# A change to a kernel

A Trainium2 kernel in Tile for eight cores. Each change is traced through the code before it is run; then its result is given, and at the end why.

## The inputs

From the reference program:

~~~python
D_MODEL = 1024
BATCH = 1
SEQ = 512
DEPTH = 2
GRID_W = 64
CTX_LEN = 256
MIX_WIDTH = D_MODEL
RET_WIDTH = MIX_WIDTH // 2
RET_HEADS = 8
RET_HEAD_DIM = RET_WIDTH // RET_HEADS
FOURIER_WIDTH = MIX_WIDTH // 4
FOURIER_GROUPS = 4
CONV_WIDTH = MIX_WIDTH // 4
CONV_GROUPS = 4
CHUNK = 128
ROPE_BASE = 10000.0
FFN_HIDDEN = ((8 * D_MODEL // 3 + 127) // 128) * 128
EPS = 1e-6
Q0 = 0
K0 = Q0 + RET_WIDTH
V0 = K0 + RET_WIDTH
G0 = V0 + RET_WIDTH
F0 = G0 + RET_WIDTH
CB0 = F0 + FOURIER_WIDTH
CC0 = CB0 + CONV_WIDTH
CH0 = CC0 + CONV_WIDTH
IN_WIDTH = CH0 + CONV_WIDTH
kernel_name = 'hybrid_retention_fourier_shortconv_dit'
_drawn_inputs = setup_float32
def setup_float32(seed: int = 0) -> dict:
    key = jax.random.key(0)
    ks = jax.random.split(key, 14)
    f32 = jnp.float32
    def nrm(k, shape, scale):
        return jax.random.normal(k, shape, f32) * scale
    base = np.log(2.0 ** (5.0 + np.arange(RET_HEADS)) - 1.0).astype(np.float32)
    return {
        'x': nrm(ks[0], (BATCH, SEQ, D_MODEL), 1.0),
        'c': nrm(ks[1], (BATCH, D_MODEL), 1.0),
        'ctx': nrm(ks[2], (BATCH, CTX_LEN, D_MODEL), 1.0),
        'c_ctx': nrm(ks[3], (D_MODEL,), 1.0),
        'w_mod': nrm(ks[4], (DEPTH, D_MODEL, 6 * D_MODEL), D_MODEL ** -0.5),
        'b_mod': nrm(ks[5], (DEPTH, 6 * D_MODEL), 0.02),
        'w_in': nrm(ks[6], (DEPTH, D_MODEL, IN_WIDTH), D_MODEL ** -0.5),
        'ret_decay_logit': jnp.asarray(base) + nrm(ks[7], (DEPTH, 2, RET_HEADS), 0.1),
        'mix_conv_w': nrm(ks[8], (DEPTH, 3, CONV_WIDTH), 3 ** -0.5),
        'w_out': nrm(ks[9], (DEPTH, MIX_WIDTH, D_MODEL), MIX_WIDTH ** -0.5),
        'ffn_w_up': nrm(ks[10], (DEPTH, D_MODEL, 2 * FFN_HIDDEN), D_MODEL ** -0.5),
        'ffn_conv_w': nrm(ks[11], (DEPTH, 3, 2 * FFN_HIDDEN), 3 ** -0.5),
        'ffn_w_down': nrm(ks[12], (DEPTH, FFN_HIDDEN, D_MODEL), FFN_HIDDEN ** -0.5),
        'final_norm_g': 1.0 + nrm(ks[13], (D_MODEL,), 0.05),
    }
def setup_float32(seed=0):
    import zlib
    import numpy as np
    out = dict(_drawn_inputs(seed))
    spreads = {}
    factors = {}
    for name, (base, spread) in spreads.items():
        noise = np.random.default_rng([zlib.crc32(name.encode()), seed]).standard_normal(out[name].shape)
        drawn = base * np.exp(spread * noise) if base else spread * noise
        out[name] = __import__('jax').numpy.asarray(drawn.astype(out[name].dtype))
    for name, factor in factors.items():
        out[name] = (out[name] * factor).astype(out[name].dtype)
    return out
def setup_inputs():
    return {k: jnp.asarray(v).astype(jnp.bfloat16) for k, v in setup_float32(0).items()}
~~~

## The kernel

This version passes the check below. Parts that the changes do not touch are left out, as marked.

~~~python
import numpy as np
import ml_dtypes
import concourse.bass as bass
from concourse import mybir
F32 = mybir.dt.float32
BF = mybir.dt.bfloat16
ALU = mybir.AluOpType
ACTF = mybir.ActivationFunctionType
AXES = ("core_a", "core_b", "hbm")
GROUPS = [list(range(8))]
EPS = 1e-6
HP = 352
PS = (128, 128, 96)
def input_shard_spec():
    return {
        "c": (None, AXES),
        "c_ctx": (AXES,),
        "w_mod": (None, AXES, None),
        "ret_decay_logit": (None, None, AXES),
        "mix_conv_w": (None, None, AXES),
        "ffn_w_down": (None, AXES, None),
    }
def _bf(a):
    return np.ascontiguousarray(a.astype(ml_dtypes.bfloat16))
def _tables():
# ... lines 26 to 40 left out
    cos = np.tile(np.cos(ang), (4, 1))
# ... lines 42 to 49 left out
def kernel(tc, ins, outs):
# ... lines 51 to 60 left out
    with contextlib.ExitStack() as es:
        es.enter_context(tc.manual_schedule(engines={ET.PE, ET.DVE, ET.Activation, ET.SP}))
        W = es.enter_context(tc.sbuf_pool(name="w", bufs=1))
        X = es.enter_context(tc.sbuf_pool(name="xch", bufs=1))
        T = es.enter_context(tc.sbuf_pool(name="tmp", bufs=2))
        PM = es.enter_context(tc.psum_pool(name="pm", bufs=4))
        PA = es.enter_context(tc.psum_pool(name="pa", bufs=2))
        PT = es.enter_context(tc.psum_pool(name="pt", bufs=1))
        PJ = es.enter_context(tc.psum_pool(name="pj", bufs=1))
        dma = nc.sync.dma_start
        V = nc.vector
        misc = W.tile([128, 256], BF, name="misc")
        cc_raw = W.tile([128, 2], BF, name="cc_raw")
        xnat = W.tile([128, 1024], BF, name="xnat")
        wmc = {}
        def load_wm(l, c):
            t = X.tile([128, 2048], BF, name=f"wm{l}{c}", tag="wm", bufs=3)
            dma(out=t[:], in_=ins["w_mod"][l, :, c * 2048:(c + 1) * 2048])
            wmc[l, c] = t
        brow = W.tile([96, 128], BF, name="brow")
        dl = W.tile([128, 4], BF, name="dl")
        cwrow = W.tile([6, 2, HP], BF, name="cwrow")
        grow = W.tile([8, 128], BF, name="grow")
        mcw = W.tile([128, 6], BF, name="mcw")
        rope = W.tile([128, 2, 512], BF, name="rope")
        dft = W.tile([128, 2, 4, 256], BF, name="dft")
        chd = W.tile([64, 64], BF, name="chd")
        wi = [W.tile([128, 8, 224], BF, name=f"wi{l}") for l in range(2)]
        wv = [W.tile([128, 8, 192], BF, name=f"wv{l}") for l in range(2)]
        wf = [W.tile([128, 8, 64], BF, name=f"wf{l}") for l in range(2)]
        wo = [W.tile([128, 1024], BF, name=f"wo{l}") for l in range(2)]
        wu = [W.tile([128, 8, 2, HP], BF, name=f"wu{l}") for l in range(2)]
        wd = [W.tile([128, 3, 1024], BF, name=f"wd{l}") for l in range(2)]
        def load_wi(l, part):
            src = ins["w_in"][l].rearrange("(k p) n -> p k n", p=128)
            if part == 0:
                for (w_, o, n, base) in ((wi, 0, 64, 0), (wi, 64, 64, 512)):
                    dma(out=w_[l][:, :, o:o + n], in_=src[:, :, bass.ds(pid * 64 + base, n)])
                for (o, base) in ((192, 2304), (128, 2560), (160, 2816)):
                    dma(out=wi[l][:, :, o:o + 32], in_=src[:, :, bass.ds(pid * 32 + base, 32)])
                return
            dma(out=wf[l][:], in_=src[:, :, bass.ds((pid // 2) * 64 + 2048, 64)])
            for (w_, o, n, base) in ((wv, 0, 64, 1024), (wv, 128, 64, 1536)):
                dma(out=w_[l][:, :, o:o + n], in_=src[:, :, bass.ds(pid * 64 + base, n)])
        def load_wo(l):
            dma(out=wo[l][0:64, :], in_=ins["w_out"][l, bass.ds(pid * 64, 64), :])
            dma(out=wo[l][96:128, :], in_=ins["w_out"][l, bass.ds(pid * 32 + 512, 32), :])
            dma(out=wo[l][64:96, :], in_=ins["w_out"][l, bass.ds(pid * 32 + 768, 32), :])
        def load_ffn(l, part):
            src = ins["ffn_w_up"][l].rearrange("(k p) n -> p k n", p=128)
            for k in range(0, 8, 4) if part == 0 else ():
                dma(out=wu[l][:, k:k + 4, 0, :], in_=src[:, k:k + 4, bass.ds(pid * HP, HP)])
                dma(out=wu[l][:, k:k + 4, 1, :], in_=src[:, k:k + 4, bass.ds(pid * HP + 2816, HP)])
            for k in range(3) if part else ():
                dma(out=wd[l][:PS[k], k, :], in_=ins["ffn_w_down"][l, 128 * k:128 * k + PS[k], :])
        nc.scalar.dma_start(out=cc_raw[:, 0:1], in_=ins["c"].rearrange("o p -> p o"))
        nc.scalar.dma_start(out=cc_raw[:, 1:2], in_=ins["c_ctx"].rearrange("(p o) -> p o", o=1))
# ... lines 118 to 127 left out
        perm = misc[:, 128:256]
        def ag(dst, src, pat, stream):
            with tc.collective(replica_groups=GROUPS, shared_outs=[dst], sems=1, stream=stream) as cc:
                (r,) = cc.sems
                inc = cc.remote_dma_broadcast_einops(dst, src, remote_sem=r, repeat=pat)
                cc.wait_inc(r, inc, acquire=[dst])
        def ag2(dst, src, stream):
            with tc.collective(replica_groups=GROUPS, shared_outs=[dst[:]], sems=1, stream=stream) as cc:
                (r,) = cc.sems
                inc = cc.remote_dma_broadcast_einops(dst[:], src, remote_sem=r, repeat="R (p f) c -> S (R p) f c",
                                                     sizes={"f": 2})
                cc.wait_inc(r, inc, acquire=[dst[:]])
        def a2a(dst, src, stream):
            with tc.collective(replica_groups=GROUPS, shared_outs=[dst], sems=1, stream=stream) as cc:
                (r,) = cc.sems
                inc = cc.remote_dma_broadcast_einops(dst, src, remote_sem=r, rearrange="R p S f -> S p R f")
                cc.wait_inc(r, inc, acquire=[dst])
        BN = "CAB"
        I32 = mybir.dt.int32
        C0, C1, C2 = 0.63541677, -0.04858394, 0.00166861
        SV = float(np.sqrt(C2 * 2.0 ** -64))
        QA = C1 * 2.0 ** -64 / SV
        QB = C0 * 2.0 ** -64
        pend = []
        def tick():
            if pend:
                pend.pop(0)()
        def drain():
            while pend:
                tick()
        def neg_rsqrt(src, n, rows=128):
            xe = T.tile([rows, n], F32, name="rq_x", tag=f"rq_x{n}")
            t = T.tile([rows, n], F32, name="rq_t", tag=f"rq_t{n}")
            w = T.tile([rows, n], F32, name="rq_w", tag=f"rq_w{n}")
            r = T.tile([rows, n], F32, name="rq_r", tag=f"rq_r{n}", bufs=3)
            V.tensor_scalar(out=xe[:], in0=src, scalar1=EPS, scalar2=None, op0=ALU.add)
            tick()
            V.tensor_scalar(out=t[:].bitcast(I32), in0=xe[:].bitcast(I32), scalar1=1, scalar2=-1,
                            op0=ALU.logical_shift_right, op1=ALU.bitwise_xor)
            tick()
            V.scalar_tensor_tensor(out=w[:], in0=t[:], scalar=2.0 ** -64, in1=t[:], op0=ALU.mult, op1=ALU.mult)
            tick()
            V.scalar_tensor_tensor(out=w[:], in0=w[:], scalar=SV * 2.0 ** -64, in1=xe[:], op0=ALU.mult, op1=ALU.mult)
            tick()
            V.scalar_tensor_tensor(out=w[:], in0=w[:], scalar=QA, in1=w[:], op0=ALU.add, op1=ALU.mult)
            tick()
            V.scalar_tensor_tensor(out=r[:], in0=w[:], scalar=QB, in1=t[:], op0=ALU.add, op1=ALU.mult)
            tick()
            return r
        epsb = W.tile([128, 1], F32, name="epsb")
        V.memset(epsb[:], EPS)
        def root(src, n, rows=128):
            r = T.tile([rows, n], F32, name="rt", tag=f"rt{n}", bufs=3)
            nc.scalar.activation(r[:], src, ACTF.Sqrt, bias=epsb[:rows])
            V.reciprocal(r[:], r[:])
            return r
        def preload(f):
            nc.scalar.activation(dmy[:], lnb[:] if f == ACTF.Silu else epsb[:], f)
        ones = W.tile([128, 128], BF, name="ones")
        V.memset(ones[:], 1.0 / 1024)
        nid = W.tile([128, 128], F32, name="nid")
        lnb = W.tile([128, 1], F32, name="lnb")
        V.memset(lnb[:], float(np.log(0.125)))
        warm_ = W.tile([128, 512], BF, name="warm")
        V.memset(warm_[:], 0.0)
        dmy = W.tile([128, 1], F32, name="dmy")
        nc.scalar.activation(dmy[:], lnb[:], ACTF.Silu)
        cs = W.tile([128, 2], BF, name="cs")
        nc.scalar.activation(cs[:], cc_raw[:], ACTF.Silu)
        pj = PJ.tile([128, 512], F32, name="pj")
        def warm(n):
            for _ in range(n):
                nc.tensor.matmul(pj[:], lhsT=warm_[:, 0:128], rhs=warm_[:], start=True, stop=True)
        nb = W.tile([128, 96], F32, name="nb")
        mod = [W.tile([128, 48, 2], F32, name=f"mod{l}") for l in range(2)]
        mrc = {}
        def mods_send(l, t0, t1, stream):
            n = t1 - t0
            pm_ = PT.tile([128, n, 2], F32, name="pmod", tag="pt")
            for j in range(n):
                nc.tensor.matmul(pm_[:, j, :], lhsT=wmc[l, (t0 + j) // 16][:, ((t0 + j) % 16) * 128:((t0 + j) % 16 + 1) * 128],
                                 rhs=cs[:], start=True, stop=True)
            snd = X.tile([128, n * 2], F32, name=f"ms{l}_{t0}")
            rcv = X.tile([128, 8, n * 2], F32, name=f"mr{n}", tag="mr")
            V.tensor_copy(snd[:], pm_[:].rearrange("p a b -> p (a b)"))
            ag(rcv[:], snd[:], "R p f -> S p R f", stream)
            mrc[l, t0] = rcv
        def mods_recv(l, t0, t1):
            n = t1 - t0
            m = mod[l][:, t0:t1, :]
            V.tensor_reduce(out=m.rearrange("p a b -> p (a b)"), in_=mrc[l, t0][:].rearrange("p r f -> p f r"),
                            axis=mybir.AxisListType.X, op=ALU.add)
            V.tensor_tensor(out=m, in0=nb[:, l * 48 + t0:l * 48 + t1].unsqueeze(2).to_broadcast([128, n, 2]), in1=m,
                            op=ALU.subtract)
        NU = 896
        dif = X.tile([128, NU], F32, name="dif")
        nc.gpsimd.iota(dif[:], pattern=[[1, NU]], base=-384, channel_multiplier=-1,
                       allow_small_or_imprecise_dtypes=True)
        Gm = [W.tile([128, NU], BF, name=f"G{l}") for l in range(2)]
        Gc = [W.tile([128, 640], BF, name=f"Gc{l}") for l in range(2)]
        def mask_a(l):
            a = X.tile([128, NU], F32, name="ma", bufs=2)
            nc.scalar.activation(a[:], dif[:], ACTF.Copy, scale=ld[:, 2 * l:2 * l + 1])
            return a
        def mask_e(l):
            lf, nlb = ld[:, 2 * l:2 * l + 1], nl[:, 2 * l + 1:2 * l + 2]
            e1 = X.tile([128, 640], BF, name="e1")
            e2 = X.tile([128, 640], BF, name="e2")
            nc.scalar.activation(e1[:], dif[:, 0:640], ACTF.Exp, bias=eb_[:, 2 * l:2 * l + 1], scale=lf)
            nc.scalar.activation(e2[:], dif[:, 0:640], ACTF.Exp, bias=eb_[:, 2 * l + 1:2 * l + 2], scale=nlb)
            nc.gpsimd.tensor_tensor(out=Gc[l][:], in0=e1[:], in1=e2[:], op=ALU.add)
        def mask_min(l, a):
            V.scalar_tensor_tensor(out=a[:], in0=dif[:], scalar=nl[:, 2 * l + 1:2 * l + 2], in1=a[:],
                                   op0=ALU.mult, op1=ALU.min)
        def mask_fin(l, a):
            nc.scalar.activation(Gm[l][:], a[:], ACTF.Exp, bias=lnb[:])
            V.scalar_tensor_tensor(out=Gm[l][:, 384:512], in0=ident, scalar=0.125, in1=Gm[l][:, 384:512],
                                   op0=ALU.mult, op1=ALU.add)
        z = W.tile([128, 4], F32, name="dz")
        za = W.tile([128, 4], F32, name="dza")
        ld = W.tile([128, 4], F32, name="ld")
        V.tensor_scalar(out=z[:], in0=dl[:], scalar1=0.0, scalar2=None, op0=ALU.min)
        V.scalar_tensor_tensor(out=za[:], in0=z[:], scalar=2.0, in1=dl[:], op0=ALU.mult, op1=ALU.subtract)
        nl = W.tile([128, 4], F32, name="nl")
        eb_ = W.tile([128, 4], F32, name="eb_")
        def decay_scalars():
            V.tensor_tensor(out=ld[:], in0=z[:], in1=za[:], op=ALU.subtract)
            V.tensor_scalar(out=nl[:], in0=ld[:], scalar1=-1.0, scalar2=None, op0=ALU.mult)
            for l in range(2):
                V.tensor_scalar(out=eb_[:, 2 * l:2 * l + 1], in0=ld[:, 2 * l:2 * l + 1], scalar1=512.0,
                                scalar2=lnb[:], op0=ALU.mult, op1=ALU.add)
                V.tensor_scalar(out=eb_[:, 2 * l + 1:2 * l + 2], in0=ld[:, 2 * l + 1:2 * l + 2], scalar1=256.0,
                                scalar2=lnb[:], op0=ALU.mult, op1=ALU.add)
        sqn = T.tile([96, 1024], BF, name="sqn", tag="xh", bufs=2)
        msn = T.tile([96, 1], F32, name="msn", bufs=1)
        preload(ACTF.Exp)
        nc.scalar.activation(sqn[:], xnat[0:96, :], ACTF.Square, scale=1.0 / 32, accum_out=msn[:])
        nc.scalar.activation(za[:], za[:], ACTF.Exp)
        nc.scalar.activation(za[:], za[:], ACTF.Ln, bias=1.0)
        preload(ACTF.Exp)
        rn = neg_rsqrt(msn[:], 1, 96)
        xh = T.tile([96, 1024], BF, name="xh", tag="xh", bufs=2)
        V.tensor_scalar(out=xh[:], in0=xnat[0:96, :], scalar1=rn[:], scalar2=None, op0=ALU.mult)
        mods_send(0, 0, 16, "M")
        decay_scalars()
        def bt(ap):
            return ap.unsqueeze(2).to_broadcast([128, 8, 32])
        def bk(ap):
            return ap.unsqueeze(1).to_broadcast([128, 8, 32])
        ptx = PM.tile([128, 8, 96], BF, name="ptx", tag="mm")
        for k in range(8):
            nc.tensor.transpose(ptx[:, k, :], xh[:, k * 128:(k + 1) * 128], ident[0:96, 0:96])
        xg = [None] * 3
        def send_x(b):
            hs = X.tile([128, 8, 32], BF, name=f"hs{b}")
            if b == 1:
                nc.scalar.copy(hs[:], ptx[:, :, 32 * b:32 * b + 32])
            else:
                V.tensor_copy(hs[:], ptx[:, :, 32 * b:32 * b + 32])
            hb = X.tile([128, 8, 8, 32], BF, name=f"h{b}")
            ag(hb[:], hs[:], "R p a b -> S p R a b", BN[b])
            xg[b] = hb
        send_x(0)
# ... lines 291 to 294 left out
        xall = W.tile([128, 3, 8, 32], F32, name="xall")
        xr = [xall[:, b] for b in range(3)]
        xrp = {}
        def load_xr_pe():
            p = PM.tile([128, 8, 96], BF, name="ptr", tag="mm")
            for k in range(8):
                nc.tensor.transpose(p[:, k, :], xnat[0:96, k * 128:(k + 1) * 128], ident[0:96, 0:96])
            xrp[0] = p
        def load_xr_out():
            V.tensor_copy(xall[:].rearrange("p b k t -> p k b t"), xrp[0][:].rearrange("p k (b t) -> p k b t", b=3))
        pb = PT.tile([128, 96], BF, name="pb", tag="pt")
        nc.tensor.transpose(pb[:], brow[:], ident[0:96, 0:96])
        V.tensor_scalar(out=nid[:], in0=ident, scalar1=-1.0, scalar2=None, op0=ALU.mult)
        V.tensor_scalar(out=nb[:], in0=pb[:], scalar1=-1.0, scalar2=None, op0=ALU.mult)
# ... lines 309 to 315 left out
        def prep_wi_a(l):
            wfT = T.tile([64, 8, 128], BF, name="wfT", tag="xh", bufs=2)
            p1 = PM.tile([64, 8, 128], BF, name="pwf", tag="mm")
            for k in range(8):
                nc.tensor.transpose(p1[:, k, :], wf[l][:, k, :], ident)
            V.tensor_copy(wfT[:], p1[:])
            wfT_[l] = wfT
        def prep_wi_b(l):
            p2 = PM.tile([128, 8, 64], F32, name="mm", tag="mm")
            for k in range(8):
                nc.tensor.matmul(p2[:, k, :], lhsT=wfT_[l][:, k, :], rhs=chd[:], start=True, stop=True)
            (V.tensor_copy if l else nc.scalar.copy)(wv[l][:, :, 64:128], p2[:])
        hbuf = {}
        psh = W.tile([128, 8, 2], F32, name="psh")
        def modulate(b, na=0, np_=0):
            s = 0 if b > 0 else 1
            hm = X.tile([128, 8, 256], BF, name=f"hm{b}", tag=f"rc{b}")
            for k in range(8):
# ... lines 334 to 337 left out
                else:
                    eng = nc.gpsimd if k >= 8 - na - np_ else V
                    eng.tensor_scalar(out=o_, in0=xg[b][:, :, k, :], scalar1=sc_, scalar2=mod[0][:, k, s:s + 1],
                                      op0=ALU.mult, op1=ALU.subtract)
            hbuf[b] = hm[:].rearrange("p k t -> p k t")
        def gate(ap):
            V.memset(ap, 0.0)
        def loads0():
            gate(rope[0:1, 0, 0:1])
            dma(out=rope[:], in_=rope_d[:, :, :])
            load_wm(0, 1)
            load_wm(0, 2)
            cwsrc = ins["ffn_conv_w"].rearrange("l t c -> (l t) c")
            dma(out=cwrow[:, 0, :], in_=cwsrc[:, bass.ds(pid * HP, HP)])
            dma(out=cwrow[:, 1, :], in_=cwsrc[:, bass.ds(pid * HP + 2816, HP)])
            dma(out=dft[:], in_=dft_d[:, :, :, :])
            load_wo(0)
        def loads0_ffn():
            gate(wu[0][0:1, 0, 0, 0:1])
            load_ffn(0, 0)
            load_ffn(0, 1)
        mcwf = W.tile([128, 6], F32, name="mcwf")
        dg = W.tile([128, 6, 32], BF, name="dg")
        def prep_dg():
            nc.gpsimd.tensor_copy(mcwf[0:32, :], mcw[0:32, :])
            for j in range(6):
                nc.gpsimd.tensor_scalar(out=dg[0:32, j, :], in0=ident[0:32, 0:32], scalar1=mcwf[0:32, j:j + 1],
                                        scalar2=None, op0=ALU.mult)
        rbuf, upre = {}, {}
        racc = {}
        def red_pre(b):
            ps = PA.tile([128, 8, 32], F32, name="psum_r", tag="pa")
            nc.tensor.matmul(ps[:].rearrange("p a b -> p (a b)"), lhsT=nid[:], rhs=xr[b].rearrange("p a b -> p (a b)"),
                             start=True, stop=False)
            racc[b] = ps
        def red_sum(b):
            pre = b in racc
            ps = racc.pop(b) if pre else PA.tile([128, 8, 32], F32, name="psum_r", tag="pa")
            for r in range(8):
                nc.tensor.matmul(ps[:].rearrange("p a b -> p (a b)"), lhsT=ident, rhs=rbuf[b][:, r, :],
                                 start=(r == 0 and not pre), stop=(r == 7))
            return ps, pre
        def red(b, mod_sc):
            s = 0 if b > 0 else 1
            ps, pre = red_sum(b)
            sq = T.tile([128, 8, 32], BF, name="sq", bufs=3)
            u = T.tile([128, 8, 32], F32, name="upre", bufs=3)
            if pre:
                nc.scalar.activation(sq[:], ps[:], ACTF.Square)
                V.tensor_tensor(out=u[:], in0=ps[:], in1=bt(mod_sc(s)), op=ALU.mult)
                upre[b] = (sq, u, ps)
                return
            V.tensor_tensor(out=xr[b], in0=xr[b], in1=ps[:], op=ALU.subtract)
            nc.scalar.activation(sq[:], xr[b], ACTF.Square)
            nc.gpsimd.tensor_tensor(out=u[:], in0=xr[b], in1=bt(mod_sc(s)), op=ALU.mult)
            upre[b] = (sq, u, None)
        def sc_of(l, which):
            o = 24 * which + 8
            return lambda s: mod[l][:, o:o + 8, s]
        def nrm(b, l, which):
            s = 0 if b > 0 else 1
            sq, u, acc = upre[b]
            ps = PT.tile([128, 32], F32, name="pn", tag="pt")
            for k in range(8):
                nc.tensor.matmul(ps[:], lhsT=ones[:], rhs=sq[:, k, :], start=(k == 0), stop=(k == 7))
            if acc is not None:
                rs = root(ps[:], 32)
                nc.scalar.mul(xr[b], acc[:], -1.0)
            else:
                rs = neg_rsqrt(ps[:], 32)
            hs = X.tile([128, 32, 8] if which == 0 else [128, 8, 32], BF, name=f"hs{b}")
            if which == 0:
                h1 = T.tile([128, 8, 32], F32, name="h1")
                V.tensor_tensor(out=h1[:], in0=u[:], in1=bk(rs[:]), op=ALU.mult)
                V.tensor_tensor(out=hs[:].rearrange("p t k -> p k t"), in0=h1[:], in1=bt(mod[l][:, 0:8, s]), op=ALU.subtract)
                hb = X.tile([128, 8, 32, 8], BF, name=f"h{b}")
                hbuf[b] = hb[:].rearrange("p r t k -> p k (r t)")
            else:
                V.tensor_tensor(out=hs[:], in0=u[:], in1=bk(rs[:]), op=ALU.mult)
                hb = X.tile([128, 8, 8, 32], BF, name=f"h{b}")
                hbuf[b] = hb[:].rearrange("p r k t -> p k r t")
            ag(hb[:], hs[:], "R p a b -> S p R a b", BN[b])
        def proj_send(b, l, goff, lhs_fn, rhs_fn, nk):
            s = 0 if b > 0 else 1
            snd = X.tile([128, 8, 8, 32], BF, name=f"sd{b}")
            pss = []
            kg = [range(nk)] if nk < 3 else [range(nk - 1), [nk - 1]]
            for g, ks in enumerate(kg):
                for d in range(0, 8, 2):
                    if g == 0:
                        pss.append(PM.tile([128, 2, 256], F32, name="mm", tag="mm"))
                    ps = pss[d // 2]
                    for i in range(2):
                        for k in ks:
                            nc.tensor.matmul(ps[:, i, :], lhsT=lhs_fn(k, d + i), rhs=rhs_fn(k),
                                             start=(k == 0 and (nk == 1 or i == 0)),
                                             stop=(k == nk - 1 and (nk == 1 or i == 1)))
                    if g == len(kg) - 1:
                        if d // 2 % 2:
# ... lines 437 to 444 left out
            rc = X.tile([128, 8, 256], BF, name=f"rc{b}")
            a2a(rc[:], snd[:].rearrange("p s d t -> p s (d t)"), BN[b])
            rbuf[b] = rc
        NB = (256, 512)
        qT = [W.tile([64, n], BF, name=f"qT{i}") for i, n in enumerate(NB)]
        kT = W.tile([64, 768], BF, name="kT")
        vf = W.tile([128, 6, 192], BF, name="vf")
        sg = W.tile([128, 6, 64], BF, name="sg")
        ccb = W.tile([96, 768], BF, name="ccb")
        zp = [W.tile([32, n + 2], BF, name=f"zp{i}") for i, n in enumerate(NB)]
# ... lines 455 to 457 left out
        y = [W.tile([128, n], BF, name=f"y{i}") for i, n in enumerate(NB)]
        def hk(b, k):
            return hbuf[b][:, k]
        def inproj_a(b, l, kv_only=False, mid=None):
            c0 = 256 * b
            ps = PM.tile([128, 256], F32, name="mm", tag="mm")
            for k in range(8):
                nc.tensor.matmul(ps[:], lhsT=wi[l][:, k, 0:128], rhs=hk(b, k), start=(k == 0), stop=(k == 7))
            if b == 0:
                if not kv_only:
                    nc.scalar.copy(qT[0][:, :], ps[0:64, :])
                nc.scalar.copy(kT[:, 0:256], ps[64:128, :])
            else:
                x0 = 256 * (b - 1)
                qk = T.tile([128, 256], BF, name="qk")
# ... lines 473 to 475 left out
            if not kv_only:
                pc = PM.tile([96, 256], F32, name="mm", tag="mm")
                for k in range(8):
                    nc.tensor.matmul(pc[:], lhsT=wi[l][:, k, 128:224], rhs=hk(b, k), start=(k == 0), stop=(k == 7))
            if b > 0:
                pr = PA.tile([128, 256], F32, name="prope", tag="pa")
                nc.tensor.matmul(pr[:], lhsT=perm, rhs=qk[:], start=True, stop=True)
                ra = T.tile([128, 256], BF, name="ra")
                rb = T.tile([128, 256], BF, name="rb")
# ... lines 485 to 487 left out
                V.tensor_tensor(out=kT[:, c0:c0 + 256], in0=ra[64:128, :], in1=rb[64:128, :], op=ALU.add)
            if not kv_only:
                nc.scalar.copy(ccb[0:32, c0:c0 + 256], pc[0:32, :])
                nc.scalar.copy(ccb[64:96, c0:c0 + 256], pc[64:96, :])
# ... lines 492 to 494 left out
        def inproj_b(b, l, kv_only=False):
            nv = 64 if kv_only else 192
            pv = PM.tile([128, 2, 192], F32, name="mm", tag="mm")
            for j in range(2):
                for k in range(8):
                    nc.tensor.matmul(pv[:, j, 0:nv], lhsT=hbuf[b][:, k, 128 * j:128 * j + 128], rhs=wv[l][:, k, 0:nv],
                                     start=(k == 0), stop=(k == 7))
            V.tensor_copy(vf[:, 2 * b:2 * b + 2, 0:nv], pv[:, :, 0:nv])
        def inproj(b, l, kv_only=False):
            inproj_a(b, l, kv_only)
            inproj_b(b, l, kv_only)
        def gates(i):
            t0, nt = ((0, 2), (2, 4))[i]
            nc.scalar.activation(sg[:, t0:t0 + nt, :], vf[:, t0:t0 + nt, 128:192], ACTF.Silu)
        sts = {}
        def score(i, l, j, pool=False):
            n = NB[i]
            ps = PM.tile([128, n], F32, name="mm", tag="mm")
            nc.tensor.matmul(ps[:], lhsT=kT[:, 128 * j:128 * j + 128], rhs=qT[i][:, :], start=True, stop=True)
            jt = j if i == 0 else j - 2
            if i == 1 and j < 2:
                g = Gc[l][:, 128 - 128 * j:128 - 128 * j + n]
            else:
                g = Gm[l][:, 384 - 128 * jt:384 - 128 * jt + n]
            st = T.tile([128, n], BF, name="st", tag=f"st{i}", bufs=6 if i else 2)
            if pool:
                sr = T.tile([128, n], BF, name="sr")
                nc.scalar.copy(sr[:], ps[:])
                nc.gpsimd.tensor_tensor(out=st[:], in0=sr[:], in1=g, op=ALU.mult)
            else:
                V.tensor_tensor(out=st[:], in0=ps[:], in1=g, op=ALU.mult)
            sts[i, j] = st
        po_, pg_, rr_ = {}, {}, {}
        def ov(i, tiles, first, last):
            nt = NB[i] // 128
            if first:
                po_[i] = PA.tile([128, nt, 64], F32, name="po", tag="pa")
            po = po_[i]
            for jj, j in enumerate(tiles):
                for t in range(nt):
                    nc.tensor.matmul(po[:, t, :], lhsT=sts[i, j][:, 128 * t:128 * t + 128], rhs=vf[:, j, 0:64],
                                     start=(first and jj == 0 and t == 0),
                                     stop=(last and jj == len(tiles) - 1 and t == nt - 1))
        def head_norm(i):
            nt = NB[i] // 128
            t0 = 0 if i == 0 else 2
            po = po_[i]
            osq = T.tile([128, nt, 64], F32, name="osq", tag=f"osq{i}", bufs=1)
            nc.scalar.activation(osq[:], po[:], ACTF.Square, scale=0.125)
            ms = T.tile([128, nt], F32, name="ms", tag=f"ms{i}")
            V.tensor_reduce(out=ms[:], in_=osq[:], axis=mybir.AxisListType.X, op=ALU.add)
            pg = T.tile([128, nt, 64], BF, name="pg", tag=f"pg{i}", bufs=1)
            rr = root(ms[:], nt) if i else None
            V.tensor_tensor(out=pg[:], in0=po[:], in1=sg[:, t0:t0 + nt, :], op=ALU.mult)
            if not i:
                rr = neg_rsqrt(ms[:], nt)
            yn = T.tile([128, nt, 64], BF, name="yn", tag=f"yn{i}", bufs=1)
            for t in range(nt):
                V.tensor_scalar(out=yn[:, t, :], in0=pg[:, t, :], scalar1=rr[:, t:t + 1], scalar2=None,
                                op0=ALU.mult)
            rr_[i] = yn
        def head_out(i):
            nt = NB[i] // 128
            py = PM.tile([64, nt, 128], BF, name="mm", tag="mm")
            for t in range(nt):
                nc.tensor.transpose(py[:, t, :], rr_[i][:, t, :], ident)
            for h in range(0, nt, 2):
                nc.scalar.mul(y[i][0:64, 128 * h:128 * h + 256], py[:, h:h + 2].rearrange("p a b -> p (a b)"),
                              1.0 if i else -1.0)
        def mconv(i, l):
            n = NB[i]
            c0 = 0 if i == 0 else 256
            pc = PA.tile([128, n], F32, name="pcv", tag="pa")
            for t in range(3):
                nc.tensor.matmul(pc[64:96, :], lhsT=dg[0:32, 3 * l + t, :], rhs=zp[i][:, t:t + n],
                                 start=(t == 0), stop=(t == 2), tile_position=(0, 64))
            return pc
        def mconv_out(i, pc):
            n = NB[i]
            c0 = 0 if i == 0 else 256
            V.tensor_tensor(out=y[i][64:96, :], in0=pc[64:96, :], in1=ccb[64:96, c0:c0 + n], op=ALU.mult)
        fs_ = {}
        def four_prep():
            fs = T.tile([128, 2, 2, 64], BF, name="fs", bufs=1)
            V.tensor_tensor(out=fs[:, 0], in0=vf[:, 2:4, 64:128], in1=vf[:, 4:6, 64:128], op=ALU.add)
            V.tensor_tensor(out=fs[:, 1], in0=vf[:, 2:4, 64:128], in1=vf[:, 4:6, 64:128], op=ALU.subtract)
            fs_[0] = fs
        def four(i):
            if i == 0:
                pf = PT.tile([128, 256], F32, name="pf", tag="pt")
                for k in range(4):
                    kt, cs_ = divmod(k, 2)
                    nc.tensor.matmul(pf[96:128, :], lhsT=vf[:, kt, 64 + 32 * cs_:96 + 32 * cs_], rhs=dft[:, kt, cs_, :],
                                     start=(k == 0), stop=(k == 3), tile_position=(0, 96))
                nc.scalar.mul(y[0][96:128, :], pf[96:128, :], 1.0 / 16)
            else:
                fs = fs_[0]
                pf = PT.tile([128, 2, 256], F32, name="pf", tag="pt")
                for eo in range(2):
                    for k in range(4):
                        kt, cs_ = divmod(k, 2)
                        nc.tensor.matmul(pf[96:128, eo, :], lhsT=fs[:, eo, kt, 32 * cs_:32 * cs_ + 32],
                                         rhs=dft[:, kt, 2 * eo + cs_, :], start=(k == 0), stop=(k == 3),
                                         tile_position=(0, 96))
                nc.scalar.mul(y[1][96:128, :].rearrange("p (s e) -> p e s", e=2), pf[96:128, :, :], 512.0 ** -0.5)
        def wout(b, l):
            i, z0 = (0, 0) if b == 0 else (1, 256 * (b - 1))
            proj_send(b, l, 16, lambda k, d: wo[l][:, d * 128:d * 128 + 128], lambda k: y[i][:, z0:z0 + 256], 1)
        cw = W.tile([128, 3, 2, 6], F32, name="cw")
        dcv = W.tile([128, 2, 3, 3, 128], BF, name="dcv")
        def prep_dcv(l):
            for p in range(1 if l else 0, 3):
                for t in range(3):
                    V.tensor_scalar(out=dcv[:PS[p], l, p, t, 0:PS[p]], in0=ident[:PS[p], :PS[p]],
                                    scalar1=cw[:PS[p], p, 1, 3 * l + t:3 * l + t + 1], scalar2=None, op0=ALU.mult)
        def prep_cw():
            pc = PT.tile([128, 3, 2, 6], BF, name="pcw", tag="pt")
            for k in range(3):
                for v in range(2):
                    nc.tensor.transpose(pc[:PS[k], k, v, :], cwrow[:, v, 128 * k:128 * k + PS[k]], ident[0:6, 0:6])
            V.tensor_copy(cw[:, 0:2], pc[:, 0:2])
            V.tensor_copy(cw[:96, 2], pc[:96, 2])
        ub = [W.tile([128, 3, 2, n + 2], BF, name=f"ub{i}") for i, n in enumerate(NB)]
        for i, n in enumerate(NB):
            nc.gpsimd.memset(ub[i][:, :, :, 0:1], 0.0)
            nc.gpsimd.memset(ub[i][:, :, :, n + 1:n + 2], 0.0)
        aT = [W.tile([128, 3, n], BF, name=f"aT{i}") for i, n in enumerate(NB)]
        shb = W.tile([128, 8, 2], BF, name="shb")
        bsh = W.tile([128, 3, 2, 2], F32, name="bsh")
        def prep_bias_a(l):
            nc.gpsimd.tensor_copy(shb[:], mod[l][:, 24:32, :])
        def prep_bias_b(l):
            ps = PT.tile([128, 3, 2, 2], F32, name="pbs", tag="pt")
            for p in range(3):
                for v in range(2):
                    for k in range(8):
                        nc.tensor.matmul(ps[:PS[p], p, v, :], lhsT=wu[l][:, k, v, 128 * p:128 * p + PS[p]],
                                         rhs=shb[:, k, :], start=(k == 0), stop=(k == 7))
            V.tensor_scalar(out=bsh[:, 0:2], in0=ps[:, 0:2], scalar1=-1.0, scalar2=None, op0=ALU.mult)
            V.tensor_scalar(out=bsh[:96, 2], in0=ps[:96, 2], scalar1=-1.0, scalar2=None, op0=ALU.mult)
        def up(b, l, p):
            i, z0 = (0, 0) if b == 0 else (1, 256 * (b - 1))
            m = PS[p]
            ps = PM.tile([128, 2, 256], F32, name="mm", tag="mm")
            for v in range(2):
                for k in range(8):
                    nc.tensor.matmul(ps[:m, v, :], lhsT=wu[l][:, k, v, 128 * p:128 * p + m], rhs=hk(b, k),
                                     start=(k == 0), stop=(k == 7))
            s = 0 if b > 0 else 1
            for v in (1, 0):
                nc.scalar.activation(ub[i][:m, p, v, 1 + z0:1 + z0 + 256], ps[:m, v, :], ACTF.Identity,
                                     bias=bsh[:m, p, v, s:s + 1])
        def fconv(b, l, p):
            i = 0 if b == 0 else 1
            t0, t1 = ((0, 256), (0, 255), (255, 512))[b]
            n = t1 - t0
            m = PS[p]
            cv = T.tile([128, 2, 258], BF, name="cv")
            sl = T.tile([128, 258], BF, name="sl")
            on_pe = p > 0 or b == 0
            if on_pe:
                pg = PA.tile([128, 257], F32, name="pgc", tag="pa")
                for t in range(3):
                    nc.tensor.matmul(pg[:m, 0:n], lhsT=dcv[:m, l, p, t, 0:m], rhs=ub[i][:m, p, 1, t0 + t:t1 + t],
                                     start=(t == 0), stop=(t == 2))
            def tap(t, v):
                u_ = ub[i][:m, p, v, t0 + t:t1 + t]
                c_ = cw[:m, p, v, 3 * l + t:3 * l + t + 1]
                if t == 1:
                    V.tensor_scalar(out=cv[:m, v, 0:n], in0=u_, scalar1=c_, scalar2=None, op0=ALU.mult)
                else:
                    V.scalar_tensor_tensor(out=cv[:m, v, 0:n], in0=u_, scalar=c_, in1=cv[:m, v, 0:n],
                                           op0=ALU.mult, op1=ALU.add)
            def fin():
                nc.scalar.activation(sl[:m, 0:n], pg[:m, 0:n] if on_pe else cv[:m, 1, 0:n], ACTF.Silu)
                V.tensor_tensor(out=aT[i][:m, p, t0:t1], in0=cv[:m, 0, 0:n], in1=sl[:m, 0:n], op=ALU.mult)
            return [lambda t=t, v=v: tap(t, v) for t in (1, 0, 2) for v in ((0,) if on_pe else (1, 0))] + [fin]
        def fconv_all(b, l, p):
            for f in fconv(b, l, p):
                f()
        def down(b, l):
            i, z0 = (0, 0) if b == 0 else (1, 256 * (b - 1))
            proj_send(b, l, 40, lambda k, d: wd[l][:PS[k], k, d * 128:d * 128 + 128],
                      lambda k: aT[i][:PS[k], k, z0:z0 + 256], 3)
        mods_recv(0, 0, 16)
        V.tensor_scalar(out=psh[:], in0=mod[0][:, 0:8, :], scalar1=-1.0, scalar2=None, op0=ALU.mult)
        warm(6)
        modulate(0, 2)
        loads0()
        modulate(1, 2)
        inproj_a(0, 0, mid=lambda: prep_wi_a(0))
        modulate(2, 3)
        inproj_a(1, 0, mid=lambda: prep_wi_b(0))
        a1 = mask_a(1)
        mask_e(1)
        prep_dg()
        inproj_b(0, 0)
        mask_min(0, a0)
        inproj_b(1, 0)
        mods_send(0, 16, 48, "M")
        loads0_ffn()
        mask_min(1, a1)
        mask_fin(0, a0)
        mask_fin(1, a1)
        inproj(2, 0)
        preload(ACTF.Silu)
        score(1, 0, 0, True)
        score(1, 0, 1, True)
        gates(1)
        gates(0)
        preload(ACTF.Sqrt)
        score(1, 0, 2)
        score(1, 0, 3)
        score(1, 0, 4)
        score(1, 0, 5)
        pcx = mconv(1, 0)
        ov(1, (2, 3), True, False)
        four_prep()
        mconv_out(1, pcx)
        mods_recv(0, 16, 48)
        ov(1, (0, 1, 4, 5), False, True)
        prep_bias_a(0)
        load_xr_pe()
        prep_cw()
        head_norm(1)
        four(1)
        warm(3)
        head_out(1)
        wout(1, 0)
        wout(2, 0)
        load_xr_out()
        red_pre(1)
        red_pre(2)
        prep_bias_b(0)
        prep_dcv(0)
        red(1, sc_of(0, 1))
        warm(2)
        nrm(1, 0, 1)
        score(0, 0, 0)
        score(0, 0, 1)
        red(2, sc_of(0, 1))
        four(0)
        nrm(2, 0, 1)
        preload(ACTF.Silu)
        def ctx_mix():
            ov(0, (0, 1), True, True)
            mconv_out(0, mconv(0, 0))
        def ffn_chain(units, l, hooks=None):
            prev = None
            for n_, u in enumerate(units):
                up(u[0], l, u[1])
                if prev:
                    fconv_all(prev[0], l, prev[1])
                prev = u
                for f in (hooks or {}).get(n_, ()):
                    f()
            fconv_all(prev[0], l, prev[1])
        def loads1():
            gate(wi[1][0:1, 0, 0:1])
            gate(wf[1][0:1, 0, 0:1])
            for h in range(3):
                load_wm(1, h)
            load_wi(1, 0)
            load_wi(1, 1)
            load_wo(1)
            load_ffn(1, 0)
            load_ffn(1, 1)
            dma(out=grow[:], in_=ins["final_norm_g"].rearrange("(t c) -> t c", c=128))
        AB = [(b, p) for b in (1, 2) for p in range(3)]
        ffn_chain(AB, 0, {0: (loads1, ctx_mix), 1: (lambda: head_norm(0),),
                          2: (lambda: head_out(0),), 3: (lambda: wout(0, 0),)})
        mods_send(1, 0, 48, "M")
# ... lines 767 to 782 left out
        fconv_all(0, 0, 1)
        fconv_all(0, 0, 2)
        down(0, 0)
        prep_dcv(1)
        inproj_a(1, 1)
        red(0, sc_of(1, 0))
        inproj_b(1, 1)
        nrm(0, 1, 0)
        inproj_a(2, 1)
        preload(ACTF.Silu)
        inproj_b(2, 1)
        score(1, 1, 2, True)
        score(1, 1, 3, True)
        gates(1)
        preload(ACTF.Sqrt)
        score(1, 1, 4)
        score(1, 1, 5)
        inproj(0, 1, kv_only=True)
        score(1, 1, 0)
        score(1, 1, 1)
        pcx = mconv(1, 1)
        mconv_out(1, pcx)
        ov(1, (4, 5, 2, 3), True, False)
        ov(1, (0, 1), False, True)
        four_prep()
        prep_bias_a(1)
        head_norm(1)
        four(1)
        warm(4)
        head_out(1)
        wout(1, 1)
        wout(2, 1)
        red_pre(1)
        red_pre(2)
        prep_bias_b(1)
        red(1, sc_of(1, 1))
        warm(3)
        nrm(1, 1, 1)
        red(2, sc_of(1, 1))
        warm(4)
        nrm(2, 1, 1)
        gT = W.tile([128, 8], F32, name="gT")
        pgt = PT.tile([128, 8], BF, name="pg", tag="pt")
        nc.tensor.transpose(pgt[:], grow[:], ident[0:8, 0:8])
        V.tensor_scalar(out=gT[:], in0=pgt[:], scalar1=-1.0, scalar2=None, op0=ALU.mult)
        warm(4)
        preload(ACTF.Silu)
        ffn_chain(AB, 1)
        preload(ACTF.Sqrt)
        red_pre(1)
        red_pre(2)
        down(1, 1)
        down(2, 1)
        def red_out(b):
            ps, _ = red_sum(b)
            sq = T.tile([128, 8, 32], BF, name="sq", bufs=3)
            nc.scalar.activation(sq[:], ps[:], ACTF.Square)
            u = T.tile([128, 8, 32], BF, name="uo")
            V.tensor_tensor(out=u[:], in0=ps[:], in1=bt(gT[:, :]), op=ALU.mult)
            return sq, u
        def stat_out(b, sq, u):
            ps = PT.tile([32, 1], F32, name="pn", tag="pt")
            for k in range(8):
                nc.tensor.matmul(ps[:], lhsT=sq[:, k, :], rhs=ones[:, 0:1], start=(k == 0), stop=(k == 7))
            pfs = []
            for h in range(2):
                pf = PM.tile([32, 4, 128], BF, name="pfo", tag="mm")
                for k in range(4):
                    nc.tensor.transpose(pf[:, k, :], u[:, 4 * h + k, :], ident)
                pfs.append(pf)
            rs = root(ps[:], 1, 32)
            return pfs, rs
        so, frs = {}, {}
        for b in (1, 2):
            so[b] = red_out(b)
            pfs, rs = stat_out(b, *so[b])
            r0 = 256 * (b - 1)
            fn = X.tile([32, 1024], BF, name=f"fn{b}", tag=f"sd{b}")
            V.tensor_scalar(out=fn[:, 0:512], in0=pfs[0][:].rearrange("p a b -> p (a b)"), scalar1=rs[:], scalar2=None,
                            op0=ALU.mult)
            nc.scalar.activation(fn[:, 512:1024], pfs[1][:].rearrange("p a b -> p (a b)"), ACTF.Copy, scale=rs[:])
            fr = X.tile([128, 2, 1024], BF, name=f"fr{b}", tag="wm", bufs=3)
            ag2(fr, fn[:], BN[b])
            frs[b] = fr
        V.tensor_copy(frs[1][0:1, 0, 0:1], frs[1][0:1, 0, 0:1])
        for b in (1, 2):
            r0 = 256 * (b - 1)
            dma(out=out[0, r0:r0 + 256, :].rearrange("(p f) d -> p f d", f=2), in_=frs[b][:])
~~~

## The check

Each version is built for the chip and then run in the instruction-level simulator with its race detector on. The run must end, and the outputs must be finite and agree with the reference within bounds. A version can fail by a data race, a semaphore race, a deadlock, NaN or inf, wrong values, a read of memory that it has not written, or a refusal by the build. The simulator fills memory that was never written with NaN and refuses most reads of bytes that still belong to an earlier tile. Tile gives a tile its slot at its first write; tiles of one tag take their slots in the order in which the code first writes them, while other ready work may be reordered; a deadlock over slots is found when the kernel is built. The race detector takes semaphore waits and drains, with what follows from them, as order. Queue order serves between TensorE's matmuls and transposes, except in the row-tile case below; on another engine it does not order a compute instruction's write after an earlier compute instruction's read, whatever the distance. It also counts as data races, when nothing orders them, two engines on one PSUM bank and 32-partition quadrant, reads included; two matmuls from different row tiles of one tiling mode into one bank and quadrant; and two Pool instructions in which different Q7 cores both read or both write the same 16 partitions, the cores being counted from each operand's start partition. A wait on an engine's compute instruction covers its earlier compute instructions. Most reads of SBUF or PSUM bytes last written under another tensor's name are refused, padding included.

## Change 1, to the kernel above

~~~diff
--- before.py
+++ after.py
@@ -400,11 +400,10 @@
             ps = PT.tile([128, 32], F32, name="pn", tag="pt")
             for k in range(8):
                 nc.tensor.matmul(ps[:], lhsT=ones[:], rhs=sq[:, k, :], start=(k == 0), stop=(k == 7))
+            direct = which == 1 and b > 0
+            rs = root(ps[:], 32) if direct else neg_rsqrt(ps[:], 32)
             if acc is not None:
-                rs = root(ps[:], 32)
                 nc.scalar.mul(xr[b], acc[:], -1.0)
-            else:
-                rs = neg_rsqrt(ps[:], 32)
             hs = X.tile([128, 32, 8] if which == 0 else [128, 8, 32], BF, name=f"hs{b}")
             if which == 0:
                 h1 = T.tile([128, 8, 32], F32, name="h1")
@@ -413,7 +412,10 @@
                 hb = X.tile([128, 8, 32, 8], BF, name=f"h{b}")
                 hbuf[b] = hb[:].rearrange("p r t k -> p k (r t)")
             else:
-                V.tensor_tensor(out=hs[:], in0=u[:], in1=bk(rs[:]), op=ALU.mult)
+                if direct and acc is None:
+                    V.scalar_tensor_tensor(out=hs[:], in0=u[:], scalar=-1.0, in1=bk(rs[:]), op0=ALU.mult, op1=ALU.mult)
+                else:
+                    V.tensor_tensor(out=hs[:], in0=u[:], in1=bk(rs[:]), op=ALU.mult)
                 hb = X.tile([128, 8, 8, 32], BF, name=f"h{b}")
                 hbuf[b] = hb[:].rearrange("p r k t -> p k r t")
             ag(hb[:], hs[:], "R p a b -> S p R a b", BN[b])
@@ -623,15 +625,16 @@
         bsh = W.tile([128, 3, 2, 2], F32, name="bsh")
         def prep_bias_a(l):
             nc.gpsimd.tensor_copy(shb[:], mod[l][:, 24:32, :])
-        def prep_bias_b(l):
+        def prep_bias_b(l, ps_):
             ps = PT.tile([128, 3, 2, 2], F32, name="pbs", tag="pt")
-            for p in range(3):
+            for p in ps_:
+                m = PS[p]
                 for v in range(2):
                     for k in range(8):
-                        nc.tensor.matmul(ps[:PS[p], p, v, :], lhsT=wu[l][:, k, v, 128 * p:128 * p + PS[p]],
+                        nc.tensor.matmul(ps[:m, p, v, :], lhsT=wu[l][:, k, v, 128 * p:128 * p + m],
                                          rhs=shb[:, k, :], start=(k == 0), stop=(k == 7))
-            V.tensor_scalar(out=bsh[:, 0:2], in0=ps[:, 0:2], scalar1=-1.0, scalar2=None, op0=ALU.mult)
-            V.tensor_scalar(out=bsh[:96, 2], in0=ps[:96, 2], scalar1=-1.0, scalar2=None, op0=ALU.mult)
+            for p in ps_:
+                nc.scalar.mul(bsh[:PS[p], p], ps[:PS[p], p], -1.0)
         def up(b, l, p):
             i, z0 = (0, 0) if b == 0 else (1, 256 * (b - 1))
             m = PS[p]
@@ -698,6 +701,7 @@
         mask_fin(1, a1)
         inproj(2, 0)
         preload(ACTF.Silu)
+        four_prep()
         score(1, 0, 0, True)
         score(1, 0, 1, True)
         gates(1)
@@ -707,29 +711,27 @@
         score(1, 0, 3)
         score(1, 0, 4)
         score(1, 0, 5)
-        pcx = mconv(1, 0)
+        mconv_out(1, mconv(1, 0))
+        four(1)
         ov(1, (2, 3), True, False)
-        four_prep()
-        mconv_out(1, pcx)
+        ov(1, (0, 1, 4, 5), False, True)
+        load_xr_pe()
+        head_norm(1)
         mods_recv(0, 16, 48)
-        ov(1, (0, 1, 4, 5), False, True)
         prep_bias_a(0)
-        load_xr_pe()
         prep_cw()
-        head_norm(1)
-        four(1)
         warm(3)
         head_out(1)
+        load_xr_out()
         wout(1, 0)
         wout(2, 0)
-        load_xr_out()
         red_pre(1)
-        red_pre(2)
-        prep_bias_b(0)
+        prep_bias_b(0, (0,))
         prep_dcv(0)
         red(1, sc_of(0, 1))
-        warm(2)
+        prep_bias_b(0, (1,))
         nrm(1, 0, 1)
+        prep_bias_b(0, (2,))
         score(0, 0, 0)
         score(0, 0, 1)
         red(2, sc_of(0, 1))
@@ -800,45 +802,49 @@
         inproj(0, 1, kv_only=True)
         score(1, 1, 0)
         score(1, 1, 1)
-        pcx = mconv(1, 1)
-        mconv_out(1, pcx)
+        four_prep()
+        mconv_out(1, mconv(1, 1))
+        four(1)
         ov(1, (4, 5, 2, 3), True, False)
         ov(1, (0, 1), False, True)
-        four_prep()
         prep_bias_a(1)
         head_norm(1)
-        four(1)
         warm(4)
         head_out(1)
         wout(1, 1)
         wout(2, 1)
         red_pre(1)
-        red_pre(2)
-        prep_bias_b(1)
+        prep_bias_b(1, (0,))
+        warm(2)
         red(1, sc_of(1, 1))
-        warm(3)
+        prep_bias_b(1, (1,))
         nrm(1, 1, 1)
+        prep_bias_b(1, (2,))
         red(2, sc_of(1, 1))
         warm(4)
         nrm(2, 1, 1)
-        gT = W.tile([128, 8], F32, name="gT")
+        gT = W.tile([128, 2, 8], F32, name="gT")
         pgt = PT.tile([128, 8], BF, name="pg", tag="pt")
         nc.tensor.transpose(pgt[:], grow[:], ident[0:8, 0:8])
-        V.tensor_scalar(out=gT[:], in0=pgt[:], scalar1=-1.0, scalar2=None, op0=ALU.mult)
+        for i in range(2):
+            V.tensor_scalar(out=gT[:, i], in0=pgt[:], scalar1=2.0 * i - 1, scalar2=None, op0=ALU.mult)
         warm(4)
         preload(ACTF.Silu)
         ffn_chain(AB, 1)
         preload(ACTF.Sqrt)
-        red_pre(1)
-        red_pre(2)
         down(1, 1)
         down(2, 1)
         def red_out(b):
-            ps, _ = red_sum(b)
+            ps, pre = red_sum(b)
+            if pre:
+                src = ps[:]
+            else:
+                src = xr[b]
+                V.tensor_tensor(out=src, in0=src, in1=ps[:], op=ALU.subtract)
             sq = T.tile([128, 8, 32], BF, name="sq", bufs=3)
-            nc.scalar.activation(sq[:], ps[:], ACTF.Square)
+            nc.scalar.activation(sq[:], src, ACTF.Square)
             u = T.tile([128, 8, 32], BF, name="uo")
-            V.tensor_tensor(out=u[:], in0=ps[:], in1=bt(gT[:, :]), op=ALU.mult)
+            V.tensor_tensor(out=u[:], in0=src, in1=bt(gT[:, 0 if pre else 1]), op=ALU.mult)
             return sq, u
         def stat_out(b, sq, u):
             ps = PT.tile([32, 1], F32, name="pn", tag="pt")
@@ -855,6 +861,8 @@
         so, frs = {}, {}
         for b in (1, 2):
             so[b] = red_out(b)
+            if b == 1:
+                red_pre(2)
             pfs, rs = stat_out(b, *so[b])
             r0 = 256 * (b - 1)
             fn = X.tile([32, 1024], BF, name=f"fn{b}", tag=f"sd{b}")
~~~

### Trace

1. Hunks in order.
 - nrm: `direct` selects `root` or `neg_rsqrt`; a `scalar_tensor_tensor` with scalar -1.0 writes `hs` (tags rt32, rq_*32).
 - prep_bias_b: takes a list of p, one `pbs` tile (tag pt) per call; evacuation moves from V to ACT.
 - Layer 0: `four_prep`, `mconv_out`, `four(1)` move earlier; `mods_recv`, `prep_bias_a`, `prep_cw` move after `head_norm`; `load_xr_out` moves before `wout`; `red_pre(2)` goes; bias pieces are spread.
 - Layer 1: `four_prep` and `four(1)` move earlier; `red_pre(2)` goes; bias pieces are spread; `warm` counts change.
 - gT becomes [128,2,8] with signs -1 and +1.
 - red_out gains a branch without `red_pre`; the final `red_pre(1)` goes, and `red_pre(2)` moves after `red_out(1)`.

2. Signs in `nrm`. With red_pre, `nid` is -ident, so ps = sum - x = -(new x), and u carries a minus. `root` ends in `V.reciprocal`, so it is positive, and hs = -(true). Without red_pre, u is +, and `neg_rsqrt` starts from t = bitwise_xor with -1, whose sign bit is set, so r is negative and hs = -(true).
 New cases: (which 1, b=1, acc set) gives root and tensor_tensor: minus. (which 1, b=2, acc None) gives u positive, root positive, times -1.0: minus. (b=0) gives neg_rsqrt with u positive: minus. All three agree with the consumers, which expect the negative (`bsh` is scaled by -1.0 too).

3. Can acc be set while `direct` is false? That needs a red_pre before a which=0 or b=0 nrm. The printed calls `red(0, sc_of(1, 0))` and `nrm(0, 1, 0)` have no red_pre. The calls for b=1,2 at the layer boundary lie in lines 767 to 782, left out. No printed line shows a red_pre there, so no fault can be drawn from them.

4. Is the residual kept current? Layer 0, b=1: `nc.scalar.mul(xr[b], acc[:], -1.0)` still runs after root. b=2: racc is empty, so red runs `V.tensor_tensor(out=xr[b], ... op=ALU.subtract)`, then Square on ACT and `u` on gpsimd, these two from SBUF. GpSimd reads `xr[b]` and `mod`, no PSUM. Layer 1 is the same. Both xr are new x before the final reduction.

5. The new vector operand: `in0=u[:]` is F32 [128,8,32], and `in1=bk(rs[:])` is [128,32] broadcast to [128,8,32]. Both are SBUF at partition 0, the output is BF in SBUF, and the scalar is an immediate. The same two operands fed tensor_tensor, and scalar_tensor_tensor is used with mult/mult in neg_rsqrt. u comes from gpsimd; the tile dependency places the wait. Legal.

6. prep_bias_b by hand. p=0: m=128, for each v eight matmuls into ps[:128,0,v,:], start at k=0. Each group ends before the next start, so the cleared bits of the bank cost nothing: the Trainium skill's PSUM page says first_mm clears bits, not data. p=2: m=96. ACT then reads ps[:m,p], [m,2,2], exactly what this call wrote, and writes bsh[:m,p]. No unwritten PSUM slot of another p is read, although each call has a fresh tile. Consumers: `up` reads bsh[:m,p,v,s] for m=PS[p]; all three pieces are issued before `ffn_chain(AB, 0, ...)`, and likewise before `ffn_chain(AB, 1)`.
 All printed calls pass the tuple: 0 with (0,),(1,),(2,), and 1 the same. bsh overwritten in layer 1 comes after layer 0's `up` reads, a write after read that Tile tracks.

7. PT has one slot. Layer 0 sequence: pf (four(1), read by nc.scalar.mul), pcw (read by V), pbs0 (ACT), pbs1 (ACT), pn for b=1 (ACT Sqrt), pbs2 (ACT), pf for four(0), pn for b=2. Each tile's readers are issued before the next tile's first write, so each waits only backwards: no cycle. Layer 1: pf, pbs0, pbs1, pn, pbs2, pn, pgt. pgt is read twice by V, both before the next user. Closed.

8. PA has two slots. Layer 0: pcv is read by mconv_out before po; po is read by head_norm's Square and `pg`; then psum_r for b=1, held until the scalar.mul in nrm(1), and one psum_r for b=2 at red(2). At most two live. At the end: red_out(1) takes one and V reads it; red_pre(2) takes the other; red_out(2) pops racc[2] and closes it with stop at r=7. The first of its matmuls has start False, which accumulates onto the nid product in the same bank, and PA's other user has a different bank. Closed.

9. PM: ptr is taken at load_xr_pe and now freed by load_xr_out before wout instead of after. Between lies py of head_out, so two of four slots are held. wout releases each of its tiles in its own loop (evacuation lines left out). Pressure falls.

10. Data for moved readers. Layer 0 four_prep reads vf[:,2:6,64:128]; inproj_b(1,0) and inproj(2,0) wrote columns 0:192 before it. mconv reads zp and dg, written in inproj_a (partly left out) and prep_dg, already issued. four(1) reads fs and dft, loaded in loads0, and writes y[1][96:128], read only by wout. mods_recv(0,16,48) still precedes prep_bias_a (24:32), wout's gate from 16, and red's sc_of(0,1) at 32:40. head_norm uses none of mod. cw is made by prep_cw before prep_dcv.
 Layer 1: four_prep follows inproj_b(1,1) and (2,1); fs has bufs=1, and its earlier tile's last reader is layer 0's four(1). Closed.

11. load_xr_out writes xall before `red_pre(1)` and `red(2)` read it. The reads of xr[2] by V, ACT and gpsimd follow a write under the same name.

12. Final output signs. b=1: racc empty, src = xr[1] - ps = +(new x), times gT[:,1], scalar 2·1-1 = +1, gives +g·x. b=2: pre true, ps = -(x), times gT[:,0] = -g, gives +. root is positive for both. `bt(gT[:, 0])` is [128,8] widened to [128,8,32]. xr[2] is current when red_pre(2) reads it, by step 4. u tile `uo` has two buffers for two trips. gT adds 32 bytes per partition.

13. Weighing: signs, slots, producers and operand rules closed. The riskiest new access is the prep_bias_b split with ACT reading a one-slot PT bank between nrm's matmuls; it closes at `nc.scalar.mul(bsh[:PS[p], p], ps[:PS[p], p], -1.0)`, which reads only what its call wrote and is issued before the next pt tile. The residue is the left-out layer boundary. A pass is expected.

Verdict before the run: it passes the check (chance of passing: 87 in 100).

### Result

The version passed the check.

## Why change 1 passed

A near version deadlocked:

~~~text
concourse.bass_interp.DeadlockException: Deadlock detected!
Tile pn_822 (needed by I-823, InstMatmult from kernel.py::402) is waiting for a slot of tag 'pt' of pool 'pt' (bufs=1); all of that tag's slots are held by pbs_766.
If the tiles on a line above must be live at the same time, raise bufs= for their tag or give some of them another tag.
Core 0, ins I-824, InstMatmult from kernel.py::402 deadlocked waiting for instruction I-823, InstMatmult from kernel.py::402 to start in instruction I-824
Core 0, ins I-825, InstMatmult from kernel.py::402 deadlocked waiting for instruction I-824, InstMatmult from kernel.py::402 to start in instruction I-825
[cut]
~~~

From that version to this one:

~~~diff
--- before.py
+++ after.py
@@ -626,9 +626,6 @@
         def prep_bias_a(l):
             nc.gpsimd.tensor_copy(shb[:], mod[l][:, 24:32, :])
-        pbs_ = {}
         def prep_bias_b(l, ps_):
-            if l not in pbs_:
-                pbs_[l] = PT.tile([128, 3, 2, 2], F32, name="pbs", tag="pt")
-            ps = pbs_[l]
+            ps = PT.tile([128, 3, 2, 2], F32, name="pbs", tag="pt")
             for p in ps_:
                 m = PS[p]
~~~

The place most easily broken is the single slot of tag "pt" once `prep_bias_b` runs as three calls around `nrm`. The calls are `prep_bias_b(0, (0,))`, `prep_bias_b(0, (1,))`, `nrm(1, 0, 1)`, `prep_bias_b(0, (2,))`, and `nrm` takes its own `pn` tile from the same tag.

What keeps it right is `ps = PT.tile([128, 3, 2, 2], F32, name="pbs", tag="pt")` inside the call. Each piece gets a fresh tile, whose last reader, `nc.scalar.mul(bsh[:PS[p], p], ps[:PS[p], p], -1.0)`, is issued before the tag's next tile is first written. The slot can then be handed on.

The near version kept one tile per layer in `pbs_[l]`. Its last accesses are those of the `(2,)` call, written after `nrm`. `pn` must wait for that tile's release, while the release depends on instructions behind `pn`'s matmuls in TensorE's program order. The message says this: `pn_822` waits for tag 'pt' (bufs=1), held by `pbs_766`, and the next `pn` matmuls I-824 and I-825 wait behind I-823.

The deciding rule, that a tile holds its slot until all its accessors are done, comes from the message and the code. The build finds it, so no program reaches a chip.

The split costs nothing in values, because each call reads only the columns it wrote.

The trace in hindsight. The forecast was right. Steps 6 and 7 decided it: step 6 notes "a fresh tile" per call and that ACT reads only what that call wrote, and step 7 lists the pt tiles in order and finds each waits only backwards. The near version's deadlock is the failure those steps ruled out.

Step 2 has a false sign. It leaves out that `mods_recv` stores the modulation negated, since `nb` holds the negated bias and the partial sums are subtracted from it. So `u` is positive with `red_pre` and negative without it, and every branch of `nrm` with `which == 1` gives a positive `hs`. The consumers expect that: `shb` is the negated shift, and the factor -1.0 in `bsh` makes its bias positive again. The step's conclusion that the branches agree still holds, because the same sign was dropped from each. Step 12 holds when recounted: both final outputs are positive.

Steps 3, 9 and 10 rest partly on left-out lines: the layer boundary, evacuation in `proj_send`, and `zp` in `inproj_a`. The pass settles for the simulator their doubts about order and values.

To carry over. When one helper that fills a PSUM tile is split into calls with another user of the same one-slot tag between them, check whether each call takes its own tile or one tile stays live across the other user.
